# A change to a kernel

A Trainium2 kernel in Tile. Each change is traced through the code before it is run; then its result is given, and at the end why.

## The inputs

From the reference program:

~~~python
D_MODEL = 1024
BATCH = 1
SEQ = 256
DEPTH = 2
CHUNK = 64
Q_BLOCK = 128
MLA_HEADS = 8
Q_LORA = 384
KV_LORA = 256
QK_NOPE = 64
QK_ROPE = 32
V_HEAD = 64
ROPE_THETA = 10000.0
MLSTM_HEADS = 8
MLSTM_HEAD_DIM = 64
MLSTM_W = MLSTM_HEADS * MLSTM_HEAD_DIM
MLSTM_CONV = 4
D_FF = 2816
FFN_CONV = 3
MLA_W = MLA_HEADS * V_HEAD
IN_SIZES = (Q_LORA, KV_LORA, QK_ROPE,
            MLSTM_W, MLSTM_W, MLSTM_W, MLSTM_W,
            MLSTM_HEADS, MLSTM_HEADS,
            D_MODEL, D_MODEL)
IN_COLS = sum(IN_SIZES)
DEPTH_2 = 1
GRID_W = 64
CTX_LEN = 256
HEAD_DIM = D_MODEL // 16
A_HEADS = 4
B_HEADS = 4
C_HEADS = 8
A_WIDTH = A_HEADS * HEAD_DIM
B_WIDTH = B_HEADS * HEAD_DIM
C_WIDTH = C_HEADS * HEAD_DIM
MIX_WIDTH = A_WIDTH + B_WIDTH + C_WIDTH
HGRN_CHUNK = 16
HGRN_F_FLOOR = 1e-20
RWKV_W_RANK = 64
RWKV_A_RANK = 64
RWKV_G_RANK = 128
RWKV_LN_EPS = 64e-5
NA_WIN_ROWS = 8
NA_WIN_COLS = 16
NA_COL_BLOCK = 16
NA_KEY_COLS = NA_COL_BLOCK + NA_WIN_COLS
N_GROUPS = 4
D_EXPERT = 512
def setup_inputs(seed=0):
    out = dict(first_inputs(seed))
    for name, value in second_inputs(seed + 1).items():
        if name != "x":
            out[name + "_2"] = value
    return out
def setup_inputs(seed=0):
    import zlib
    import numpy as np
    out = dict(_drawn_inputs(seed))
    spreads = {}
    factors = {'norm_mix_w': 7.831,
     'q_norm_w': 8.0,
     'kv_norm_w': 8.0,
     'mlstm_conv_b': 23.409,
     'mlstm_head_norm_w': 8.0,
     'norm_ffn_w': 5.479,
     'ffn_conv_b': 5.765,
     'norm1_gain_2': 8.0,
     'norm2_gain_2': 40.008,
     'b_ada_2': 3.024,
     'hgrn_gn_gain_2': 64.0,
     'rwkv_w_up_2': 28.832,
     'rwkv_a0_2': 8.0,
     'rwkv_kk_scale_2': 200.0,
     'rwkv_k_a_2': 8.0,
     'rwkv_ln_gain_2': 200.0,
     'rwkv_ln_bias_2': 200.0,
     'na_q_gain_2': 64.0,
     'na_k_gain_2': 64.0,
     'na_rpb_2': 200.0,
     'b_router_group_2': 64.0,
     'b_router_expert_2': 64.0,
     'ctx_2': 4.313,
     'c_ctx_2': 6.004,
     'rwkv_w0_2': 8.0}
    for name, (base, spread) in spreads.items():
        noise = np.random.default_rng([zlib.crc32(name.encode()), seed]).standard_normal(out[name].shape)
        drawn = base * np.exp(spread * noise) if base else spread * noise
        out[name] = jnp.asarray(drawn.astype(out[name].dtype))
    for name, factor in factors.items():
        out[name] = (out[name] * factor).astype(out[name].dtype)
    return out
~~~

## The kernel

This version passes the check below. Parts that the changes do not touch are left out, as marked.

~~~python
import math
from contextlib import ExitStack, contextmanager, nullcontext
import numpy as np
import concourse.bass as bass
import concourse.tile as tile
from concourse import bass_isa, mybir
from concourse._compat import with_exitstack
F32 = mybir.dt.float32
F32R = mybir.dt.float32r
BF16 = mybir.dt.bfloat16
I32 = mybir.dt.int32
AF = mybir.ActivationFunctionType
OP = mybir.AluOpType
AX = mybir.AxisListType
PSUM = bass.MemoryType.PSUM
P = 128
T = 256
NEG = -1.0e30
PSUM_BUFS = {"d": 2, "a": 3, "y": 2, "f": 1}
RK_FIRST = (0, 4)
CX_RAW, CX_RATE = 4, 0.8
NA_AHEAD, NA_STEP = 2, 2
EW = {"ew0": 3, "ew1": 6, "ew2": 1}
SLOTS = ["ew0"] * 3 + ["hhi", "hlo", "late"] + ["ew1"] * 6 + ["raw"] * 3 + ["parts"] * 3 + ["ctx", "two", "ew2"]
OUT_RATES = (0.4, 1.0, 1.0, 0.5)
CX_AT = 3
HG, MID_FIRST, MID_BUFS, RK_SECOND = "fy", 3, 4, (3, 0)
# ... lines 28 to 36 left out
class Blocks:
    def __init__(self):
        self.flat, self.at, self.n = [], {}, 0
    def add(self, name, *parts):
        a = np.concatenate([np.ascontiguousarray(x) for p in parts for x in p], axis=1)
        assert a.dtype == np.float32
        self.at[name] = (self.n, a.shape[1])
        for c in range(0, a.shape[1], 2048):
            x = a[:, c : c + 2048]
            self.flat.append(x.ravel())
            self.n += x.size
    def array(self):
        return np.concatenate(self.flat)
def _tblk(w, cols=None, n=P):
    w = w if cols is None else w[:, cols]
    K, C = w.shape
    return [w[k * P : k * P + P, c : c + n] for c in range(0, C, n) for k in range(K // P)]
# ... lines 54 to 57 left out
def _ffn_order():
    seq, j = [], 0
    for g, n in enumerate(FFN_GROUPS):
# ... lines 61 to 67 left out
class Vecs:
    def __init__(self):
        self.parts, self.at, self.n = [], {}, 0
    def add(self, name, a):
        a = np.asarray(a, np.float32)
        if a.ndim == 1:
            a = a[:, None]
        if a.shape[0] < P:
            a = np.concatenate([a, np.zeros((P - a.shape[0], a.shape[1]), np.float32)])
        self.at[name] = (self.n, a.shape[1])
        self.parts.append(a)
        self.n += a.shape[1]
    def array(self):
        return np.ascontiguousarray(np.concatenate(self.parts, axis=1))
def _lat_cols():
    o = np.cumsum([0, 384, 256, 32, 512, 512, 512, 512, 8, 8, 1024, 1024])
    r = lambda i: list(range(o[i], o[i + 1]))
    z = lambda n: [-1] * n
# ... lines 86 to 95 stand in the diff
    c = Vecs()
    c.add("ident", np.eye(P))
    blk = np.zeros((P, P))
    blk[:64, :64] = 1
    blk[64:, 64:] = 1
    c.add("blk", blk)
    reset = np.ones((P, T))
    reset[:, ::64] = 0
    c.add("reset", reset)
    a, c = c, Vecs()
    inv = (np.float32(10000.0) ** (-np.arange(16, dtype=np.float32) / np.float32(16))).astype(np.float32)
    c.add("inv", np.tile(inv, 8))
    c.add("sgn", np.tile(np.repeat([-1.0, 1.0], 16), 4))
    rep = np.zeros((P, P))
    for p in range(64, 128):
# ... lines 111 to 122 stand in the diff
def _consts2():
    c = Vecs()
    t = np.arange(P)
    q = np.arange(T)
    invq = (np.float32(10000.0) ** (-np.arange(16, dtype=np.float32) / np.float32(16))).astype(np.float32)
    ang = np.concatenate([(q // 64).astype(np.float32)[:, None] * invq, (q % 64).astype(np.float32)[:, None] * invq], axis=1)
    c.add("nacos", np.tile(np.cos(ang).T, (4, 1)))
    c.add("nasin", np.tile(np.concatenate([-np.sin(ang).T, np.sin(ang).T]), (2, 1)))
    perm = np.zeros((P, P))
    perm[t, t ^ 32] = 1
    c.add("perm", perm)
# ... lines 134 to 138 left out
    c.add("down8", np.tile(8 - np.arange(8.0), (P, 1)))
    c.add("count32", np.tile(1 + np.arange(32.0), (P, 1)))
    e, c = c, Vecs()
    s, u = np.arange(64)[:, None], np.arange(64)[None, :]
# ... lines 143 to 148 left out
        same = s // (2 * b) == u // (2 * b)
# ... lines 150 to 153 left out
    qc, kc = t[:, None] % 64, np.arange(64)[None, :]
    w0 = np.clip(qc - 8, 0, 48)
    c.add("nawin", np.where((kc >= w0) & (kc < w0 + 16), 0.0, NEG))
    return k, r, e, n, c
def prep(inputs):
# ... lines 159 to 167 left out
    r = lambda i: np.arange(o[i], o[i + 1])
    first = np.cumsum((0,) + FFN_GROUPS)
    ffn = np.arange(5632).reshape(2, 22, P).transpose(1, 0, 2).reshape(-1)
    for l in range(2):
        s = str(l)
        win = np.concatenate([f["w_in"][l], np.zeros((1024, 1), np.float32)], axis=1)
        w.add("lat" + s, _by_rows(_tblk(win, np.array(_lat_cols()))))
# ... lines 175 to 187 left out
        v.add("qn" + s, _cols(f["q_norm_w"][l]))
        v.add("kvn" + s, _cols(f["kv_norm_w"][l]))
        v.add("cw" + s, np.concatenate([_cols(f["mlstm_conv_w"][l][j]) for j in range(4)], axis=1))
        v.add("cb" + s, _cols(f["mlstm_conv_b"][l]))
        gb = np.zeros((P, 1), np.float32)
# ... lines 193 to 227 left out
    v.add("nk", np.tile(g["na_k_gain"][0], 2))
    a["wup2"] = np.concatenate([g["rwkv_w_up"][0].reshape(P, 256), g["rwkv_a_up"][0].reshape(P, 256), g["rwkv_g_up"][0]], axis=1)
    rp = np.zeros((8, 15, 127), np.float32)
    rp[:, :, 48:79] = g["na_rpb"][0]
    st = rp.strides
# ... lines 233 to 250 left out
        self.pos, self.raw, self.c, self.b = 0, None, -1, -1
# ... lines 252 to 267 left out
class Net:
    def __init__(self, ctx, tc, A, vat, cat, out, dbg=None):
# ... lines 270 to 275 left out
        self.cp, self.ap, self.wp = pool("cp"), pool("ap"), pool("wp")
        self.pp = pool("pp", space=PSUM)
# ... lines 278 to 280 left out
        self.ones = self.cp.tile([P, P], F32, name="ones")
# ... lines 282 to 298 left out
    def tick(self):
        for e in list(self.bg):
            e[2] += e[1]
            while e[2] >= 1:
                e[2] -= 1
                if next(e[0], self) is self:
                    self.bg.remove(e)
                    break
# ... lines 307 to 309 left out
    def V(self, name, j=0, n=1):
        o, _ = self.vat[name]
        return self.vec[:, o + j : o + j + n]
    def C(self, name):
        g, o, n = self.cat[name]
        return self.kon[g][:, o : o + n]
    def uid(self, s):
        self.n += 1
        return f"{s}_{self.n}"
    def ps(self, tag):
        return self.pp.tile([P, 512], F32, tag=tag, bufs=PSUM_BUFS[tag], name=self.uid(tag))
    def tmp(self, cols, tag, dt=F32, bufs=2, rows=P):
        name = self.uid(tag)
        if cols in self.BUFS and rows == P:
            tag, bufs = f"t{cols}", self.BUFS[cols]
        return self.tp.tile([rows, cols], dt, tag=tag, bufs=bufs, name=name)
# ... lines 326 to 330 left out
        at = self.last.get(what)
        f = []
        with self.tc.issue_after(at) if at is not None and what in self.order else nullcontext():
            yield f
        self.last[what] = f[0].ins
    def load(self, src, pool=None, bufs=3):
        n = src.shape[-1]
        raw = (pool or self.wp).tile([P, 2048], F32, tag="raw", bufs=bufs, name=self.uid("raw"))
# ... lines 339 to 343 left out
        hi = self.wp.tile([P, 1024], F32R, tag="hi", bufs=3, name=self.uid("hi"))
# ... lines 345 to 351 left out
    def split(self, hi, lo, src, eng=None):
        self.nc.scalar.copy(hi, src)
        (eng or self.nc.vector).tensor_tensor(lo, src, hi.bitcast(F32), OP.subtract)
    def pair(self, pool, n, tag, bufs=1):
        return tuple(pool.tile([P, n, T], F32R, tag=tag + s, bufs=bufs, name=self.uid(tag + s)) for s in ("hi", "lo"))
    @staticmethod
    def parts(h, ks):
        return [(h[0][:, k, :], h[1][:, k, :]) for k in ks]
    def mm3(self, out, st, h, first=True, last=True):
# ... lines 361 to 367 left out
    def mm3n(self, outs, st, h, width, shared=True, first=True, last=True):
# ... lines 369 to 377 left out
    def proj(self, st, h, n=2):
        ps = self.ps("d")
        for c in range(n):
            self.mm3(ps[:, c * T : c * T + T], st, h)
        return ps
    def proj_steps(self, st, h, n=2):
        ps = self.ps("d")
# ... lines 385 to 390 left out
        ps = [self.ps("d") for _ in range(2)]
# ... lines 392 to 399 left out
        nc.scalar.activation(th, t, AF.Tanh, scale=0.5)
# ... lines 401 to 403 left out
    def ada(self, src, c, bias, mod, parts, pool=None):
        nc = self.nc
        for s in parts:
            for q in range(4 * s, 4 * s + 4):
                raw = self.load(src[q], pool, 3 if pool is None else CX_RAW)
# ... lines 409 to 415 left out
    def pin(self):
        self.tc.keep_in_program_order(self.nc.scalar.preload_act_table_set("natural_log_exp_and_others"))
    def rstd(self, out, ss, d, eps=None, pin=True):
        nc = self.nc
        if pin:
            self.pin()
        nc.scalar.activation(out, ss, AF.Ln, bias=(eps or self.eps6)[: out.shape[0]], scale=1.0 / d)
        nc.scalar.activation(out, out, AF.Exp, scale=-0.5)
    def two(self, tag=None):
        self.twos += 1
        return self.np.tile([P, 2, T], F32, tag=tag or ("twoa", "twob")[self.twos % 2], bufs=2, name=self.uid("two"))
# ... lines 427 to 442 left out
        ps = self.ps("f")
        self.sumsq(ps[:, :T], x, adds)
        r = self.sp.tile([P, T], F32, tag="rstd", name=self.uid("rstd"))
        self.rstd(r, ps[:, :T], 1024)
        return r
    def scaled(self, x, r, gain, shift):
        nc = self.nc
        hhi, hlo = self.pair(self.ap, 8, "h")
        for k in range(8):
# ... lines 452 to 455 left out
            a = nc.scalar.activation(hhi[:, k, :], t, AF.Identity, bias=shift[:, k : k + 1])
            if k == 0:
                self.normed = a.ins
            b = nc.vector.scalar_tensor_tensor(hlo[:, k, :], t, shift[:, k : k + 1], hhi[:, k, :].bitcast(F32), OP.add, OP.subtract)
        self.normed_v = b.ins
        return self.parts((hhi, hlo), range(8))
    def norm_mod(self, x, norm, scale, shift, adds=True):
        gain = self.np.tile([P, 8], F32, tag="gain", name=self.uid("gain"))
        self.nc.vector.scalar_tensor_tensor(gain, scale, 1.0, norm, OP.add, OP.mult)
        return self.scaled(x, self.rstd_x(x, adds), gain, shift)
    def norms(self, x, norm, scale, shift):
        nc, w = self.nc, self.V("fnw", 0, 8)
        gain, w2 = (self.np.tile([P, 8], F32, tag=t, name=self.uid(t)) for t in ("gain", "gw"))
        nc.vector.scalar_tensor_tensor(gain, scale, 1.0, norm, OP.add, OP.mult)
# ... lines 470 to 474 left out
        ps, pw = self.ps("f"), self.ps("a")
        self.sumsq(ps[:, :T], x, weighted=(pw[:, :T], w2))
        r, r2 = self.sp.tile([P, T], F32, tag="rstd", name=self.uid("rstd")), self.tmp(T, "rstd2")
        self.rstd(r2, pw[:, :T], 1024, eps2)
        self.rstd(r, ps[:, :T], 1024, pin=False)
# ... lines 480 to 483 left out
    def transpose(self, out, in_):
        k = in_.shape[0]
        self.nc.tensor.transpose(out, in_, self.C("ident")[:k, :k])
    def rope_tables(self, pool):
        nc = self.nc
        pi = self.tmp(T, "rpi", I32)
        nc.sync.dma_start(pi, self.A["pos"].to_broadcast([P, T]))
        ang, n, r = (self.tmp(T, "rp" + s) for s in "abc")
        nc.vector.tensor_copy(ang, pi)
        nc.vector.tensor_scalar(ang, ang, self.C("inv"), None, OP.mult)
        magic = 12582912.0
        nc.vector.tensor_scalar(n, ang, 1.0 / (2 * math.pi), magic, OP.mult, OP.add)
        nc.vector.tensor_scalar(n, n, magic, None, OP.subtract)
# ... lines 497 to 504 left out
        self.sin, self.cos, self.cs = (pool.tile([P, T], F32, name="rope" + s) for s in ("sin", "cos", "cs"))
        nc.scalar.activation(self.sin, r, AF.Sin)
        nc.vector.tensor_scalar(self.sin, self.sin, self.C("sgn"), None, OP.mult)
# ... lines 508 to 510 left out
        nc.scalar.activation(self.cos, n, AF.Sin)
        nc.vector.tensor_copy(self.cs[64:96, :], self.cos[64:96, :])
        nc.vector.tensor_copy(self.cs[96:128, :], self.sin[96:128, :])
    def mixer(self, l, mp, x, mod):
        nc = self.nc
        s = str(l)
        mt = lambda shape, name, dt=F32, tag=None: mp.tile([P] + shape, dt, tag=tag or name, name=self.uid(name))
        v2 = lambda ap: ap.rearrange("p (a t) -> p a t", a=2)
        h = self.norm_mod(x, self.V("nmix" + s, 0, 8), mod[:, 8:16], mod[:, 0:8])
        self.tick()
        if l == 0:
# ... lines 522 to 585 stand in the diff
            st = Stream(self, "cv" + s)
            cw = self.tmp(40, "cwh")
            nc.vector.tensor_scalar(cw, self.V("cw" + s, 0, 40), 0.5, None, OP.mult)
            for i in range(4):
                ps = self.proj(st, h)
                for c in range(2):
                    j = 2 * i + c
                    acc = self.tmp(T, "cacc")
                    src = ps[:, c * T : c * T + T]
                    nc.scalar.activation(acc, src, AF.Identity, bias=cw[:, 32 + j : 33 + j], scale=cw[:, 24 + j : 25 + j])
                    for d in (1, 2, 3):
# ... lines 597 to 602 left out
            for c in range(2):
                ps = self.ps("d")
                self.mm3n([ps[:, :T], ps[:, T:]], st, h, T)
                nc.scalar.copy(vm[:, :, c * T : c * T + T], v2(ps))
# ... lines 607 to 610 left out
        nc.scalar.activation(e1, e1, AF.Exp)
        nc.scalar.activation(e1, e1, AF.Ln, bias=self.one[:8])
        nc.vector.tensor_scalar(lf, gf, 0.0, None, OP.min)
        nc.vector.tensor_tensor(lf, lf, e1, OP.subtract)
        b = self.tmp(T, "bcum", bufs=1, rows=8)
        nc.vector.tensor_tensor_scan(b, self.C("reset")[:8], lf, 0.0, OP.mult, OP.add)
        ap = gi
        nc.vector.tensor_tensor(ap, gi, b, OP.subtract)
        cm = self.tmp(T, "cm", bufs=1, rows=8)
        nc.vector.tensor_tensor_scan(cm, self.C("resetn")[:8], ap, 0.0, OP.add, OP.max)
# ... lines 621 to 630 left out
        nc.vector.tensor_tensor(ch(nm), ch(cm), sml[:, 0:4].unsqueeze(2).to_broadcast([8, 4, 64]), OP.max)
        nc.vector.scalar_tensor_tensor(ng, nm, -1.0, b, OP.mult, OP.subtract)
# ... lines 633 to 635 left out
        nc.vector.memset(off, NEG)
# ... lines 637 to 641 left out
        for c in range(4):
            nc.vector.tensor_tensor(ch(rr[:, c * T : c * T + T]), ch(ap), ov[:, c, :].unsqueeze(2).to_broadcast([8, 4, 64]),
                                    OP.add)
        pm = self.ps("a")
        for k in range(2):
            for i in range(2):
                self.transpose(pm[:, (2 * k + i) * 8 : (2 * k + i) * 8 + 8], mrow[:, k * T + i * P : k * T + i * P + P])
        mcol = mt([2, 2, 8], "mcol")
        nc.vector.tensor_copy(mcol, pm[:, :32].rearrange("p (k i h) -> p k i h", k=2, i=2))
        guard = mt([2, 8], "guard")
        nc.scalar.activation(guard, mcol[:, 1], AF.Exp)
        conv = conv()
# ... lines 654 to 684 stand in the diff
        def gates():
            st = Stream(self, "gt" + s)
            for i in range(10):
                dst = sgo[:, 2 * i : 2 * i + 2, :] if i < 2 else sg[:, 2 * i - 4 : 2 * i - 2, :]
                nc.scalar.activation(dst, v2(self.proj(st, h)), AF.Tanh, scale=0.5)
                yield
        gates = gates()
        py = [self.ps("y") for _ in range(2)]
        den = mt([2, 8], "den")
        for hd in range(8):
            b0 = 64 * (hd % 2)
            pe = self.ps("a")
            for c in range(4):
                c0, nk = ((0, P), (P, T))[c // 2]
                nc.tensor.matmul(pe[64 * (c % 2) : 64 * (c % 2) + 64, c0 : c0 + nk], self.C("ident")[0:8, hd : hd + 1].to_broadcast([8, 64]),
                                 rr[:, c * T : c * T + nk], start=c < 2, stop=False, skip_group_check=True)
            for o in (0, 2 * P):
                nc.tensor.matmul(pe[:, o : o + P], self.identb, self.laterb, start=False, stop=True, skip_group_check=True)
            wgt = self.tmp(384, "wgt")
            nc.scalar.activation(wgt[:, :P], pe[:, :P], AF.Exp, bias=mcol[:, 0, 0, hd : hd + 1])
            nc.scalar.activation(wgt[:, P:], pe[:, P : 3 * P], AF.Exp, bias=mcol[:, 0, 1, hd : hd + 1])
            ps = self.ps("a")
            for i, (c0, nk) in enumerate(((0, P), (P, T))):
                nc.tensor.matmul(ps[:, c0 : c0 + nk], qk[b0 : b0 + 64, hd // 2, i * P : i * P + P],
                                 qk[b0 : b0 + 64, 4 + hd // 2, :nk], start=True, stop=True, skip_group_check=True)
            e = self.tmp(384, "esm")
            for i, (c0, nk) in enumerate(((0, P), (P, T))):
                nc.vector.scalar_tensor_tensor(e[:, c0 : c0 + nk], ps[:, c0 : c0 + nk], 0.125, wgt[:, c0 : c0 + nk], OP.mult,
                                               OP.mult, accum_out=den[:, i, hd : hd + 1])
            next(gates, None)
            self.pv(py, e, vm, hd)
            self.tick()
        d2 = self.tmp(16, "den2")
        dv = d2.rearrange("p (a b) -> p a b", a=2)
# ... lines 719 to 725 stand in the diff
        for i, hm in enumerate(hms):
            nc.vector.tensor_tensor(v8(hm), v8(py[i]), d2[:, 8 * i : 8 * i + 8].unsqueeze(2).to_broadcast([P, 8, 64]), OP.mult)
            sq = self.tmp(512, "hsq")
            nc.scalar.activation(sq, hm, AF.Square)
            nc.vector.tensor_reduce(ss[:, 8 * i : 8 * i + 8], v8(sq), AX.X, OP.add)
        for _ in gates:
            pass
        self.rstd(ss, ss, 64)
        for i, hm in enumerate(hms):
            nc.vector.tensor_tensor(v8(hm), v8(hm), ss[:, 8 * i : 8 * i + 8].unsqueeze(2).to_broadcast([P, 8, 64]), OP.mult)
            for j in range(4):
                self.transpose(pt[j // 2][:, (j % 2) * T + i * P : (j % 2) * T + i * P + P], hm[:, j * P : j * P + P])
        hn = self.tmp(4, "hnh")
        nc.vector.tensor_scalar(hn, self.V("hn" + s, 0, 4), 0.5, None, OP.mult)
        for j in range(4):
            t = self.tmp(T, "hmt")
            nc.vector.scalar_tensor_tensor(t, sgo[:, j, :], 1.0, pt[j // 2][:, (j % 2) * T : (j % 2) * T + T], OP.add, OP.mult)
            nc.scalar.activation(ym[0][:, j, :], t, AF.Identity, scale=hn[:, j : j + 1])
            nc.vector.scalar_tensor_tensor(ym[1][:, j, :], t, hn[:, j : j + 1], ym[0][:, j, :].bitcast(F32), OP.mult, OP.subtract)
        m = self.pair(self.ap, 8, "h")
        yap, ymp = self.parts(ya, range(4)), self.parts(ym, range(4))
        st = Stream(self, "br" + s)
        for j in range(0, 8, 2):
            pa, pb = self.ps("d"), self.ps("d")
            for e in range(2):
                self.mm3(pa[:, e * T : e * T + T], st, yap)
                self.mm3(pb[:, e * T : e * T + T], st, ymp)
            ta, tb = self.tmp(512, "mga"), self.tmp(512, "mgb")
            fl = lambda ap: ap.rearrange("p a t -> p (a t)")
            nc.vector.scalar_tensor_tensor(ta, fl(sg[:, j : j + 2, :]), 1.0, pa, OP.add, OP.mult)
            nc.vector.scalar_tensor_tensor(tb, fl(sg[:, 8 + j : 10 + j, :]), 1.0, pb, OP.add, OP.mult)
            nc.vector.tensor_tensor(ta, ta, tb, OP.add)
            self.split(m[0][:, j : j + 2, :], m[1][:, j : j + 2, :], v2(ta))
            self.tick()
        gh = self.np.tile([P, 8], F32, tag="gh", name=self.uid("gh"))
        nc.vector.tensor_scalar(gh, mod[:, 16:24], 0.5, None, OP.mult)
        st = Stream(self, "wo" + s)
        mp_ = self.parts(m, range(8))
        for i in range(4):
            ps = self.proj(st, mp_)
# ... lines 766 to 768 left out
            self.tick()
    def pv(self, py, e, v, hd):
# ... lines 771 to 776 left out
        c = slice(hd * 64, hd * 64 + 64)
        k = dict(skip_group_check=True)
        nc.tensor.matmul(py[0][:, c], et[:, :P], v[:, 0, c], start=True, stop=True, **k)
        nc.tensor.matmul(py[1][:, c], et[:, P : 2 * P], v[:, 0, c], start=True, stop=False, **k)
        nc.tensor.matmul(py[1][:, c], et[:, 2 * P :], v[:, 1, c], start=False, stop=True, **k)
    def ffn(self, l, fp, x, mod, rk):
        nc = self.nc
        s = str(l)
        h = self.norm_mod(x, self.V("nffn" + s, 0, 8), mod[:, 32:40], mod[:, 24:32])
        if l == 0:
            with self.tc.issue_after(self.normed):
                self.cb2 = self.silu_row(self.A["c_l"])
        st = Stream(self, "ff" + s)
# ... lines 790 to 798 left out
        for op in _ffn_order():
            n += 1
            ps = new.pop(0) if new else self.ps("dy"[n // 2 % 2])
            if op[0] == "u":
# ... lines 803 to 806 left out
                for c in range(2):
# ... lines 808 to 810 left out
                    nc.scalar.activation(acc, src, AF.Identity, bias=self.V("fcb" + s, q), scale=self.V("fcw" + s, 88 + q))
                    for d in (1, 2):
                        nc.vector.scalar_tensor_tensor(acc[:, d:], src[:, : T - d], self.V("fcw" + s, (2 - d) * 44 + q), acc[:, d:],
# ... lines 814 to 818 left out
                hh, hl = (fp.tile([P, T], F32R, tag=n, bufs=9, name=self.uid(n)) for n in ("hidh", "hidl"))
                self.split(hh, hl, g, nc.gpsimd)
# ... lines 821 to 829 left out
            self.tick()
    def norm_heads(self, py, den, hi, lo, heads=slice(0, 8)):
        nc = self.nc
        h0, n = heads.start, heads.stop - heads.start
        vh = lambda ap: ap.rearrange("p (h v) -> p h v", h=n)
        rinv = self.tmp(16, "rinv")[:, : 2 * n].rearrange("p (a b) -> p a b", a=2)
        nc.vector.reciprocal(rinv, den[:, :, heads])
        pt = [self.ps("a") for _ in range(0, n, 4)]
        for i in range(2):
            yn = self.tmp(512, "yn")[:, : 64 * n]
            nc.vector.tensor_tensor(vh(yn), vh(py[i][:, 64 * h0 : 64 * (h0 + n)]), rinv[:, i].unsqueeze(2).to_broadcast([P, n, 64]), OP.mult)
            for j in range(n // 2):
                self.transpose(pt[j // 2][:, (j % 2) * T + i * P : (j % 2) * T + i * P + P], yn[:, j * P : j * P + P])
        for j, ps in enumerate(pt):
            c = slice(2 * j, min(2 * j + 2, n // 2))
            self.split(hi[:, c, :], lo[:, c, :], ps.rearrange("p (a t) -> p a t", a=2)[:, : c.stop - c.start, :])
    def setup(self):
        nc, A = self.nc, self.A
        t = lambda shape, name: self.ap.tile([P] + shape, F32, name=name)
# ... lines 849 to 857 left out
        t = lambda shape, name: lp.tile([P] + shape, F32, name=name)
        self.naK = t([4, T], "naK")
        self.naV = t([2, 512], "naV")
        nc.vector.memset(self.rkS, 0.0)
    def ada_of(self, parts, pool=None):
        A = self.A
        for p in parts:
            l, s = p // 6, (p % 6,)
            if l < 2:
                yield from self.ada(A["ada"][l], self.cb, self.V(f"adab{l}", 0, 48), self.mods[l], s, pool)
            else:
                yield from self.ada(A["ada2"], self.cb2, self.V("adab2", 0, 48), self.mod_l, s, pool)
    def first(self):
        nc, x = self.nc, self.x
# ... lines 872 to 877 stand in the diff
                    self.rope_tables(rp)
                for l in range(2):
                    self.part = 1
                    self.background(self.ada_of(ADA_PARTS[2 * l]), ADA_RATE[2 * l])
                    with self.pool(f"mix{l}") as mp, self.phase(f"m{l}", {256: 6, 384: 5, 512: 5}):
                        self.mixer(l, mp, x, self.mods[l])
                        self.drain()
                    self.dump(f"xmid{l}", x)
                    with self.pool(f"ffn{l}") as fp, self.pool(f"rkc{l}") as kp, self.phase(f"f{l}", {256: 8, 512: 4}):
                        self.consts("rk", kp)
# ... lines 888 to 891 left out
    def hgrn_gates(self, pres, lfs, ks):
        nc = self.nc
        parts = [self.tmp(512, "hga") for _ in pres]
        for f, a in zip(pres, parts):
            nc.scalar.activation(a, f, AF.Abs)
        self.pin()
        for a in parts:
            nc.scalar.activation(a, a, AF.Exp, scale=-1.0)
        for a in parts:
            nc.scalar.activation(a, a, AF.Ln, bias=self.one)
        for f, a, lf, k in zip(pres, parts, lfs, ks):
            nc.vector.scalar_tensor_tensor(lf, f, 0.0, a, OP.min, OP.subtract)
            nc.vector.tensor_tensor(a, lf, f, OP.subtract)
            nc.scalar.activation(k, a, AF.Exp)
            nc.vector.tensor_scalar(lf, lf, math.log(1e-20), None, OP.max)
    def na_norm(self, st, h, gain, out, rope, tag):
        nc = self.nc
        v2 = lambda ap: ap.rearrange("p (a t) -> p a t", a=2)
        sqs, qs, pss = [], [], []
        for _ in out:
            ps = (yield from self.proj_steps(st, h)) if rope else self.proj(st, h)
            sq = self.two("twoa").rearrange("p a t -> p (a t)") if rope else self.tmp(512, "nsq")
            nc.scalar.activation(sq, ps, AF.Square)
            pq = self.ps(tag)
            nc.tensor.matmul(pq, self.C("blk"), sq, start=True, stop=True)
            sqs.append(sq), qs.append(pq), pss.append(ps)
            if len(out) > 1:
                yield
        self.pin()
        for sq, pq in zip(sqs, qs):
            nc.scalar.activation(sq, pq, AF.Ln, bias=self.eps6, scale=1.0 / 64)
        for o, sq, ps in zip(out, sqs, pss):
            nc.scalar.activation(sq, sq, AF.Exp, scale=-0.5)
            if not rope:
                nc.vector.scalar_tensor_tensor(o, v2(ps), gain, v2(sq), OP.mult, OP.mult)
# ... lines 927 to 930 left out
            nc.tensor.matmul(pr, self.C("perm"), t, start=True, stop=True)
            n = o[0].shape[1] // T
            bc = lambda ap: ap.unsqueeze(1).to_broadcast([P, n, T])
            vn = lambda ap: ap.rearrange("p (a t) -> p a t", a=n)
            for i, q in enumerate(o):
                nc.vector.tensor_tensor(vn(q), vn(t[:, i * n * T : (i + 1) * n * T]), bc(self.C("nacos")), OP.mult)
            nc.vector.tensor_tensor(v2(t), v2(pr), self.C("nasin").unsqueeze(1).to_broadcast([P, 2, T]), OP.mult)
            for i, q in enumerate(o):
                nc.vector.tensor_tensor(q, q, t[:, i * n * T : (i + 1) * n * T], OP.add)
    def context(self, cxp, rp):
        nc, A = self.nc, self.A
        v2 = lambda ap: ap.rearrange("p (a t) -> p a t", a=2)
        with self.pool("cx") as cx, self.phase("c", {256: 6, 512: 5}):
# ... lines 944 to 948 left out
            for i, _ in enumerate(self.ada(A["ada2"], cc, self.V("adab2", 0, 48), self.mod_c, (0, 1), cx)):
# ... lines 950 to 996 left out
    def hgrn_ctx(self, cx, h, st):
# ... lines 998 to 1004 left out
        pv = self.ps("a")
# ... lines 1006 to 1020 left out
        ps = self.ps("a")
# ... lines 1022 to 1028 left out
    def rwkv(self, rp, j, m, lat):
        nc = self.nc
        v2 = lambda ap: ap.rearrange("p (a t) -> p a t", a=2)
        ti = lambda shape, tag, bufs=1: rp.tile([P] + shape, F32, tag=tag, bufs=bufs, name=self.uid(tag))
        bc2 = lambda ap: ap.unsqueeze(1).to_broadcast([P, 2, T])
        nk = 2 if lat else 1
        mk, mv = m[f"k{j}"], m[f"v{j}"]
        up = ti([3 * T] if lat else [2 * T], "up")
        nc.scalar.dma_start(up, self.A["wup2"][:, : 3 * T if lat else 2 * T])
        sq = self.tmp(T, "ksq")
        nc.scalar.activation(sq, mk, AF.Square, scale=self.V("kk_scale", j))
        ps = self.ps("a")
# ... lines 1041 to 1043 left out
        nc.scalar.activation(sq, sq, AF.Ln, scale=2.0**16)
        nc.scalar.activation(sq, sq, AF.Exp, scale=-0.5)
# ... lines 1046 to 1057 left out
        kt, at = ti([2, T], "kt"), ti([2, T], "at")
# ... lines 1059 to 1062 left out
        before = lambda d: slice(0, 64) if d == 0 else slice(1, 65)
# ... lines 1064 to 1068 left out
        for d in range(2):
            pa = self.ps("a")
# ... lines 1071 to 1082 left out
        nc.scalar.activation(cum, cum, AF.Exp, scale=-1.0)
# ... lines 1084 to 1094 left out
            kds = self.sp.tile([P, T], F32, tag="rstd", name=self.uid("kds"))
# ... lines 1096 to 1098 left out
        vn = ti([2, P], "vn")
        ps = self.ps("a")
# ... lines 1101 to 1120 left out
        for h2 in range(2):
            hs = slice(64 * h2, 64 * h2 + 64)
            sl = lambda t: t[:, 4 * h2 : 4 * h2 + 4, :].rearrange("p (a s) c -> p a s c", a=2)
            for src, kind in ((kt, 0), (at, 1)):
                ps = self.ps("a")
                for step in range(4):
                    for p in range(2):
                        d, c, r, tok = unit(step, p)
                        nc.tensor.matmul(ps[r, step * w : step * w + w], src[hs, d, tok], kr[hs, d, :, tok], start=True, stop=True,
                                         skip_group_check=True)
                pv = ps[:, : 4 * w].rearrange("p (a s c) -> p a s c", a=2, s=2)
# ... lines 1132 to 1188 left out
        for step in range(4):
# ... lines 1190 to 1198 left out
            if lat:
                pc = self.ps("a")
                for h2 in range(2):
                    hs = slice(64 * h2, 64 * h2 + 64)
                    for p in range(2):
                        d, c, r, tok = unit(step, p)
                        nc.tensor.matmul(pc[hs, p * 64 : p * 64 + 64], S[hs, d, j, :], kr[hs, d, 1, tok], start=True, stop=True,
                                         skip_group_check=True)
# ... lines 1207 to 1240 left out
        ps = self.ps("a")
        nc.tensor.matmul(ps[:, :T], self.C("blk"), y, start=True, stop=True)
        nc.vector.scalar_tensor_tensor(y, ps[:, :T], -1.0 / 64, y, OP.mult, OP.add)
        sq = self.tmp(T, "gsq")
        nc.scalar.activation(sq, y, AF.Square)
        ps = self.ps("a")
# ... lines 1247 to 1253 left out
        ps = self.ps("a")
        nc.tensor.matmul(ps[:, :T], self.C("blk"), b, start=True, stop=True)
        nc.vector.tensor_tensor(b, ps[:, :T], mv, OP.mult)
        ps = self.ps("a")
# ... lines 1258 to 1260 left out
        hi, lo = self.y_pair(2 + j)
# ... lines 1262 to 1264 left out
        st = Stream(self, "rk")
# ... lines 1266 to 1279 left out
        for j, at in enumerate(RK_SECOND):
# ... lines 1281 to 1285 left out
    def hgrn(self, h, m):
        nc = self.nc
        v2 = lambda ap: ap.rearrange("p (a t) -> p a t", a=2)
        a, b, c = (self.ew["ew0"].tile([P, 2048], F32, tag="ew", bufs=EW["ew0"], name=self.uid("hg")) for _ in range(3))
        Q = a.rearrange("p (d j h t) -> p d j h t", d=2, j=2, h=2)
        K, G = (b[:, 1024 * i : 1024 * i + 1024].rearrange("p (d j t) -> p d j t", d=2, j=2) for i in range(2))
# ... lines 1292 to 1295 left out
        st = Stream(self, "hg")
# ... lines 1297 to 1303 left out
        ps = self.proj(st, h)
# ... lines 1305 to 1314 left out
        ps = self.proj(st, h)
        z, th = self.tmp(512, "hz"), self.tmp(512, "hth")
        nc.scalar.activation(th, ps, AF.Tanh, scale=0.5)
# ... lines 1318 to 1323 left out
        V = [t.rearrange("p a (b c) -> p (a b) c", b=2) for t in (self.two("twoa"), v1)]
# ... lines 1325 to 1344 left out
        for lev in range(8):
# ... lines 1346 to 1354 left out
            pv = self.ps(HG[1])
# ... lines 1356 to 1390 left out
            for d in range(2):
                ps = self.ps(HG[1])
                for j in range(2):
                    q = Q[:, d, j, :, (1 - d) * P : (2 - d) * P]
                    nc.tensor.matmul(ps[:, j * T : j * T + T].rearrange("p (h t) -> p h t", h=2), keys[:, d, j], q, start=True, stop=True,
                                     skip_group_check=True)
# ... lines 1397 to 1413 left out
        sq = self.tmp(512, "hsq")
        nc.scalar.activation(v2(sq), od, AF.Square)
        ps = self.ps(HG[1])
# ... lines 1417 to 1424 left out
        q, k = ([self.y_tile(i, s, F32) for i in (4, 6, 7)] for s in ("hi", "lo"))
# ... lines 1426 to 1430 left out
        st = Stream(self, "na")
# ... lines 1432 to 1441 left out
    def neighbourhood(self, np_, m):
        nc = self.nc
        q, kl, vl = m["q"], m["k"], m["vl"]
        py = [self.ps("y") for _ in range(2)]
        den = np_.tile([P, 2, 8], F32, name="naden")
        def scores(hd):
            hs = slice(64 * (hd % 2), 64 * (hd % 2) + 64)
            bias = self.two("twoa").rearrange("p a t -> p (a t)")[:, :384].rearrange("p (x c) -> p x c", c=64)
            nc.sync.dma_start(bias, self.A["rpb"][:, hd * 384 : hd * 384 + 384].rearrange("p (x c) -> p x c", c=64))
            nc.gpsimd.tensor_tensor(bias, bias, self.C("nawin").unsqueeze(1).to_broadcast([P, 6, 64]), OP.add)
            for i in range(2):
                ps = self.ps("d")
                for n, k in enumerate((kl[hd // 2][hs], self.naK[hs, hd // 2, :])):
                    nc.tensor.matmul(ps[:, n * T : n * T + T], q[hd // 2][hs, i * P : i * P + P], k, start=True, stop=True,
                                     skip_group_check=True)
                s = self.tmp(512, "nas")
                b0 = 2 * (1 - i)
# ... lines 1459 to 1461 left out
                mx = self.tmp(1, "namx", bufs=4)
# ... lines 1463 to 1469 left out
        for hd, i in todo:
# ... lines 1471 to 1494 left out
    def y_pair(self, i):
        pair = [self.y_tile(i, s, F32R).rearrange("p (a t) -> p a t", t=T) for s in ("hi", "lo")]
# ... lines 1497 to 1501 left out
        st = Stream(self, name)
# ... lines 1503 to 1510 left out
    def middle(self):
        nc, x = self.nc, self.x
        self.ew = {"ew0": self.ectx.enter_context(self.pool("ew0"))}
        with self.pool("yp") as yp, self.pool("mid") as mp, self.phase("s", {256: 3, 512: MID_BUFS}):
            self.yp, self.Y = yp, {}
            rkl = ExitStack()
            rp = rkl.enter_context(self.pool("rkl", side="right"))
# ... lines 1518 to 1560 left out
        at = self.tmp(2, "foi", bufs=3)
# ... lines 1562 to 1572 left out
        ps = self.ps("a")[:, :36]
# ... lines 1574 to 1583 left out
        ps = self.ps("a")[:, :74].rearrange("p (i c) -> p i c", i=2)
# ... lines 1585 to 1611 left out
    def route(self, mp, lg):
# ... lines 1613 to 1643 left out
        ps = self.ps("a")
        nc.tensor.matmul(ps[:, 0:64], self.C("before"), mask.rearrange("p i e -> p (i e)"), start=True, stop=False, skip_group_check=True)
        nc.tensor.matmul(ps[:, 32:64], self.ones, mask[:, 0, :], start=False, stop=True, skip_group_check=True)
        nc.vector.scalar_tensor_tensor(pos, ps[:, :64].rearrange("p (i e) -> p i e", i=2), 1.0, mask, OP.add, OP.mult)
        ge, gs, e2, p1, p2, ew = t(4, "ge"), c("gs"), c("e2"), c("p1"), c("p2"), t(8, "ew")
# ... lines 1649 to 1662 left out
    def tokens(self, pool, xn, pos, comb, tags):
# ... lines 1664 to 1668 left out
        of = lambda i: sel[:, i].rearrange("p e j -> p (e j)")
        xe = pool.tile([P, 8, P], F32, tag=tags[3], name=self.uid("xe"))
        for q in range(2):
            ps = self.ps("a")
            for k in range(4):
                d = (4 * q + k) * P
                for i in range(2):
                    nc.tensor.matmul(ps[:, k * P : k * P + P], xn[:, i, d : d + P], of(i), start=i == 0, stop=i == 1,
                                     skip_group_check=True)
# ... lines 1678 to 1687 left out
        ps = self.ps("a")
# ... lines 1689 to 1692 left out
        for i in range(2):
            nc.tensor.matmul(ps[:, T : T + 1], sw[:, i * P : i * P + P], self.ones[:, 0:1], start=i == 0, stop=i == 1,
                             skip_group_check=True)
# ... lines 1696 to 1711 left out
            w = [tile(self.wp, 2048, tag="raw", bufs=3)]
        elif kind == "parts":
            w = [tile(self.wp, 1024, tag=t, bufs=3) for t in ("hi", "lo")]
        elif kind == "ctx":
            w = [tile(self.lp, 1024, tag=t) for t in ("naK", "naV")]
# ... lines 1717 to 1729 left out
    def experts(self, tokens, wgu, wdown, g2, following=lambda: None, last=False):
# ... lines 1731 to 1743 left out
        nc.scalar.activation(a, pg, AF.Tanh, scale=0.5)
# ... lines 1745 to 1751 left out
        py = [self.ps("y") for _ in range(2)]
# ... lines 1753 to 1845 left out
~~~

## The check

Each version is built for the chip and then run in the instruction-level simulator with its race detector on. The run must end, and the outputs must be finite and agree with the reference within bounds. A version can fail by a data race, a semaphore race, a deadlock, NaN or inf, wrong values, a read of memory that it has not written, or a refusal by the build. The simulator fills memory that was never written with NaN and refuses most reads of bytes that still belong to an earlier tile. Tile gives a tile its slot at its first write; tiles of one tag take their slots in the order in which the code first writes them, while other ready work may be reordered; a deadlock over slots is found when the kernel is built. The race detector takes semaphore waits and drains, with what follows from them, as order. Queue order serves between TensorE's matmuls and transposes, except in the row-tile case below; on another engine it does not order a compute instruction's write after an earlier compute instruction's read, whatever the distance. It also counts as data races, when nothing orders them, two engines on one PSUM bank and 32-partition quadrant, reads included; two matmuls from different row tiles of one tiling mode into one bank and quadrant; and two Pool instructions in which different Q7 cores both read or both write the same 16 partitions, the cores being counted from each operand's start partition. A wait on an engine's compute instruction covers its earlier compute instructions. Most reads of SBUF or PSUM bytes last written under another tensor's name are refused, padding included.

## Change 1, to the kernel above

~~~diff
--- before.py
+++ after.py
@@ -86,10 +86,8 @@
     kr = r(2)
     return r(0) + r(7) + z(24) + r(8) + z(24) + kr + kr[16:] + kr[:16] + r(1)
 def _uq_cols():
-    nope = [h * 96 + i for h in range(8) for i in range(64)]
-    rope = [h * 96 + 64 + i for h in range(8) for i in range(32)]
-    swap = [h * 96 + 64 + (i + 16) % 32 for h in range(8) for i in range(32)]
-    return nope + rope + swap
+    head = list(range(96)) + [64 + (i + 16) % 32 for i in range(32)]
+    return [h * 96 + i for h in range(8) for i in head]
 def _ukv_cols():
     return [h * 128 + i for h in range(8) for i in range(64)] + [h * 128 + 64 + i for h in range(8) for i in range(64)]
 def _consts():
@@ -111,12 +109,7 @@
         rep[p, p % 32 :: 32] = 1
     c.add("rep", rep)
     c.add("resetn", np.where(reset > 0, 0.0, NEG))
-    mq = np.zeros((P, P))
-    mq[::32, :64] = 1
-    c.add("mq", mq)
-    mk = np.zeros((P, 64))
-    mk[::32] = NEG
-    c.add("mk", mk)
+    c.add("mk", np.where(np.arange(P)[:, None] < 64, NEG, np.zeros((P, 64))))
     t = np.arange(P)
     c.add("later", np.where(t[None, :] > t[:, None], NEG, 0.0))
     return a, c
@@ -522,64 +515,64 @@
             with self.tc.issue_after(self.normed_v):
                 nc.vector.tensor_copy(self.identb, self.C("ident"))
                 nc.vector.tensor_copy(self.laterb, self.C("later"))
+                nc.vector.tensor_copy(self.maskb, self.C("mk"))
         st = Stream(self, "lat" + s)
-        lat = mp.tile([P, 16, T], F32R, tag="lat", name=self.uid("lat"))
-        cq, ckv = (lat[:, 0:3, :], lat[:, 3:6, :]), (lat[:, 6:8, :], lat[:, 8:10, :])
-        sskv = self.ps("f")
-        ssq = sskv[:, T : T + 4]
+        lat = mt([16, T], "lat")
+        cq, ckv = (tuple(lat[:, o + i * n : o + i * n + n, :].bitcast(F32R) for i in (0, 1)) for o, n in ((0, 3), (6, 2)))
+        raw = lat[:, 10:15, :]
         sqk = mt([8, T], "sqk", F32, "qk")
-        def latent(dst, j, ps, w, sq):
-            nc.scalar.activation(sq, ps, AF.Square)
-            nc.scalar.activation(dst[0][:, j, :], ps, AF.Identity, scale=w)
-            nc.vector.scalar_tensor_tensor(dst[1][:, j, :], ps, w, dst[0][:, j, :].bitcast(F32), OP.mult, OP.subtract)
+        pn = self.ps("f")
+        bcn = lambda ap, n: ap.unsqueeze(1).to_broadcast([ap.shape[0], n, T])
+        def latent(j, ps, w):
+            nc.scalar.activation(sqk[:, j, :], ps, AF.Square)
+            nc.scalar.activation(raw[:, j, :], ps, AF.Identity, scale=w)
+        def normed(dst, j, n, d):
+            for i in range(1, n):
+                nc.vector.tensor_tensor(sqk[:, j, :], sqk[:, j, :], sqk[:, j + i, :], OP.add)
+            o = pn[:, (j > 0) * T : (j > 0) * T + T]
+            nc.tensor.matmul(o, self.ones, sqk[:, j, :], start=True, stop=True, skip_group_check=True)
+            r = self.tmp(T, "rlat")
+            self.rstd(r, o, d)
+            x = raw[:, j : j + n, :]
+            nc.vector.tensor_tensor(x, x, bcn(r, n), OP.mult)
+            self.split(*dst, x)
         p0, p1 = self.proj4(st, h)
-        latent(cq, 0, p0[:, :T], self.V("qn" + s, 0), sqk[:, 0, :])
-        latent(cq, 1, p0[:, T:], self.V("qn" + s, 1), sqk[:, 1, :])
+        latent(0, p0[:, :T], self.V("qn" + s, 0))
+        latent(1, p0[:, T:], self.V("qn" + s, 1))
+        latent(2, p1[:, :T], self.V("qn" + s, 2))
         self.tick()
         gi, gf = self.tmp(T, "gi", bufs=1, rows=8), self.tmp(T, "gf", bufs=1, rows=8)
         nc.vector.tensor_scalar(gi, p1[0:8, T:], self.V("gb" + s)[0:8], None, OP.add)
         nc.vector.tensor_scalar(gf, p1[32:40, T:], self.V("gb" + s)[32:40], None, OP.add)
         krm = mt([T], "krm")
         nc.vector.tensor_tensor(krm[64:128, :], p1[64:128, T:], self.cs[64:128, :], OP.mult)
-        latent(cq, 2, p1[:, :T], self.V("qn" + s, 2), sqk[:, 2, :])
         self.tick()
+        normed(cq, 0, 3, 384)
         p2 = self.proj(st, h)
         for j in range(2):
-            latent(ckv, j, p2[:, j * T : j * T + T], self.V("kvn" + s, j), sqk[:, 3 + j, :])
+            latent(3 + j, p2[:, j * T : j * T + T], self.V("kvn" + s, j))
         self.tick()
+        normed(ckv, 3, 2, 256)
+        qf, kf, vn = mt([8, T], "qf"), mt([8, T], "kf"), mt([2, 512], "vn")
         pk = self.ps("a")
         nc.tensor.matmul(pk[:, :T], self.C("rep")[64:128, :], krm[64:128, :], start=True, stop=True)
-        krope = mt([T], "krope")
-        nc.scalar.copy(krope, pk[:, :T])
-        qn, qr, kn, vn = mt([4, T], "qn"), mt([2, T], "qr"), mt([4, T], "kn"), mt([2, 512], "vn")
+        nc.scalar.copy(kf[64:128], bcn(pk[64:128, :T], 8))
         cqp, ckvp = self.parts(cq, range(3)), self.parts(ckv, range(2))
         st = Stream(self, "uq" + s)
+        for b in range(4):
+            pq = v2(self.proj(st, cqp))
+            nc.scalar.copy(qf[0:64, 2 * b : 2 * b + 2, :], pq[0:64])
+            nc.vector.tensor_tensor(qf[64:128, 2 * b : 2 * b + 2, :], pq[64:128], bcn(self.cs[64:128, :], 2), OP.mult)
+            if b % 2:
+                self.tick()
         for b in range(2):
-            nc.scalar.copy(qn[:, 2 * b : 2 * b + 2, :], self.proj(st, cqp))
-        for i in range(2):
-            for j in range(5):
-                nc.tensor.matmul(ssq[:, 2 * (j // 3) + i : 2 * (j // 3) + i + 1], sqk[:, j, i * P : i * P + P],
-                                 self.ones[:, 0:1], start=j in (0, 3), stop=j in (2, 4), skip_group_check=True)
-        for j in range(2):
-            nc.tensor.matmul(sskv[:, :T], self.ones, sqk[:, 3 + j, :], start=j == 0, stop=j == 1)
-        rq, rkc, rkv = self.tmp(2, "rq"), self.tmp(2, "rkc"), mt([T], "rkv")
-        self.rstd(rq, ssq[:, 0:2], 384)
-        self.rstd(rkc, ssq[:, 2:4], 256, pin=False)
-        self.rstd(rkv, sskv[:, :T], 256, pin=False)
-        nc.vector.tensor_scalar(rq, rq, (64 + 32) ** -0.5, None, OP.mult)
-        pa, pb = self.proj(st, cqp), self.proj(st, cqp)
-        qt = self.tmp(512, "qt")
-        bc2 = lambda ap: ap.unsqueeze(1).to_broadcast([P, 2, T])
-        nc.vector.tensor_tensor(qr, v2(pa), bc2(self.cos), OP.mult)
-        nc.vector.tensor_tensor(v2(qt), v2(pb), bc2(self.sin), OP.mult)
-        nc.vector.tensor_tensor(qr, qr, v2(qt), OP.add)
-        self.tick()
-        for b in range(2):
-            nc.vector.tensor_tensor(kn[:, 2 * b : 2 * b + 2, :], v2(self.proj(st, ckvp)), bc2(rkv), OP.mult)
+            pq = v2(self.proj(st, ckvp))
+            nc.scalar.copy(kf[0:64, 4 * b : 4 * b + 4 : 2, :], pq[0:64])
+            nc.vector.tensor_copy(kf[0:64, 4 * b + 1 : 4 * b + 4 : 2, :], pq[64:128])
         pv = [self.ps("d") for _ in range(2)]
         self.mm3n(pv, st, ckvp, 512, False)
         for i in range(2):
-            nc.scalar.activation(vn[:, i, :], pv[i], AF.Identity, scale=rkc[:, i : i + 1])
+            nc.scalar.copy(vn[:, i, :], pv[i])
         self.tick()
         qk, vm = mt([8, T], "qk"), mt([2, 512], "vm")
         def conv():
@@ -654,31 +647,25 @@
         py = [self.ps("y") for _ in range(2)]
         msum = mt([2, 8], "msum")
         for hd in range(8):
-            b0, r0 = 64 * (hd % 2), 32 * (hd % 4)
             ps = self.ps("a")
             for i, (c0, nk) in enumerate(((0, P), (P, T))):
-                t = slice(i * P, i * P + P)
                 o = ps[:, c0 : c0 + nk]
-                nc.tensor.matmul(o, qn[b0 : b0 + 64, hd // 2, t], kn[b0 : b0 + 64, hd // 2, :nk], start=True, stop=False,
-                                 skip_group_check=True)
-                nc.tensor.matmul(o, qr[r0 : r0 + 32, hd // 4, t], krope[r0 : r0 + 32, :nk], start=False, stop=False,
-                                 skip_group_check=True)
-                nc.tensor.matmul(o[:, nk - 64 :], self.C("mq")[r0 : r0 + 1, :], self.C("mk")[r0 : r0 + 1, :], start=False, stop=True,
-                                 skip_group_check=True)
+                nc.tensor.matmul(o, qf[:, hd, i * P : i * P + P], kf[:, hd, :nk], start=True, stop=False, skip_group_check=True)
+                nc.tensor.matmul(o[:, nk - 64 :], self.identb, self.maskb, start=False, stop=True, skip_group_check=True)
             mx = self.tmp(2, "mx", bufs=4)
             nc.vector.tensor_reduce(mx[:, 0:1], ps[:, 0:P], AX.X, OP.max)
             nc.vector.tensor_reduce(mx[:, 1:2], ps[:, P : 3 * P], AX.X, OP.max)
-            nc.vector.scalar_tensor_tensor(mx, mx, -1.0, rq, OP.mult, OP.mult)
+            nc.vector.tensor_scalar(mx, mx, -((64 + 32) ** -0.5), None, OP.mult)
             e = self.tmp(384, "esm")
-            nc.scalar.activation(e[:, :P], ps[:, :P], AF.Exp, bias=mx[:, 0:1], scale=rq[:, 0:1], accum_out=msum[:, 0, hd : hd + 1])
-            nc.scalar.activation(e[:, P:], ps[:, P : 3 * P], AF.Exp, bias=mx[:, 1:2], scale=rq[:, 1:2],
-                                 accum_out=msum[:, 1, hd : hd + 1])
+            for i, c in enumerate((slice(0, P), slice(P, 3 * P))):
+                nc.scalar.activation(e[:, c], ps[:, c], AF.Exp, bias=mx[:, i : i + 1], scale=(64 + 32) ** -0.5,
+                                     accum_out=msum[:, i, hd : hd + 1])
             next(conv, None)
             self.pv(py, e, vn, hd)
             self.tick()
         for _ in conv:
             pass
-        ya = self.pair(mp, 4, "ya")
+        ya = tuple(mt([8, T], "ya", F32R, "kf")[:, 4 * i : 4 * i + 4, :] for i in (0, 1))
         self.norm_heads(py, msum, *ya)
         sgo = mt([4, T], "sgo", F32, "vn")
         sg = mp.tile([P, 16, T], F32, tag="lat", name=self.uid("sg"))
@@ -719,7 +706,7 @@
         nc.vector.scalar_tensor_tensor(dv, den, -1.0, den, OP.mult, OP.max)
         nc.vector.tensor_tensor(dv, dv, guard, OP.max)
         nc.vector.reciprocal(d2, d2)
-        ym = (mt([4, T], "ymh", F32R, "qn"), mt([4, T], "yml", F32R, "kn"))
+        ym = tuple(mt([8, T], "ym", F32R, "qf")[:, 4 * i : 4 * i + 4, :] for i in (0, 1))
         pt = [self.ps("a") for _ in range(2)]
         v8 = lambda ap: ap.rearrange("p (h v) -> p h v", h=8)
         hms, ss = [self.tmp(512, "yn") for _ in range(2)], self.tmp(16, "hss")
@@ -872,6 +859,7 @@
         with self.pool("cxm") as cxp, self.pool("cb") as self.cbp:
             with self.pool("rope") as rp:
                 self.identb, self.laterb = (rp.tile([P, P], BF16, name=n) for n in ("identb", "laterb"))
+                self.maskb = rp.tile([P, 64], BF16, name="maskb")
                 m = self.context(cxp, rp)
                 self.part = 1
                 with self.phase("r", {}):
~~~

### Trace

1. Hunks in order.
 - `_uq_cols`: columns per head, 64 nope, 32 rope, 32 swapped; still 8 × 128 = 1024.
 - `_consts`: `mq` goes; `mk` becomes [128, 64], NEG in rows 0..63.
 - `mixer`, l == 0: `self.maskb` copied from `mk`.
 - Latents: `lat` is F32 with F32R views; `raw` is blocks 10..14; `pn` in PSUM tag "f"; `normed` scales before the up-projections.
 - `qf`, `kf` [128, 8, 256] replace `qn`, `qr`, `kn`, `krope`; `vn` copied unscaled.
 - Scores: one K=128 matmul plus an `identb`/`maskb` matmul; constant scale.
 - `ya` on tag "kf", `ym` on tag "qf".
 - `first`: `maskb` [128, 64] BF16 in pool "rope".

2. Does the new column order still give rope? Head h yields rows 0..63 nope, 64..95 rope, 96..127 swapped. `self.cs` has cos at 64:96 and signed sin at 96:128, so `qf[64:128]` holds rope·cos and swap·sin unsummed. `rep[p, p % 32 :: 32] = 1` for p from 64 to 127 makes each row m of `pk` equal krm[64 + m%32] + krm[96 + m%32], the finished rotated key. `kf[64:128]` therefore holds that key twice, and the dot product adds the two query halves against it. The sum equals the old one.

3. Does the mask keep its meaning? The old product put NEG on query rows 0..63 and the last 64 keys. The new `identb` transposed times `maskb` gives the rows of `maskb`, again NEG on rows 0..63. `np.where` of a [128,1] condition against (128,64) gives (128,64). In BF16, NEG is finite. For i=0 the `start=True` write covers columns 0..127 and the mask adds at 64..127; for i=1 the write covers 128..383 and the mask adds at 320..383. The second start clears the bank's bits but no data, as the Trainium skill's PSUM page states, and nothing accumulates on columns 0..127 afterwards.

4. Who writes `maskb` first? The copy at l == 0, under its own name, from the same constant group as `later`. Pool "rope" encloses `for l in range(2)`, so layer 1 reads live bytes.

5. The latents. `cq` is lat blocks 0..2 and 3..5, `ckv` 6..7 and 8..9, raw 10..14: all disjoint. `latent(j)` writes `sqk[:, j]` and `raw[:, j]` for j = 0..4. `normed(cq, 0, 3, 384)` adds squares 1 and 2 into 0 and multiplies by `self.ones`; `normed(ckv, 3, 2, 256)` adds 4 into 3. Every square is written before its sum. The squares are of the unweighted `ps`, while `raw` carries the weight, so `raw * r` is the normalised latent. The old factors `rq`, `rkv` and `rkc` are thereby absorbed, leaving 96^-0.5 in the maximum and in the Exp. The values agree.

6. Could `pn`, on the single slot of "f", block? It is first written in `normed(cq)` and last read by the Ln in `normed(ckv)`, with a `tick()` between. The second matmul reads only `sqk` and `self.ones`, which the background work does not write. Whether that work takes tag "f" is in left-out lines; no cycle follows from the printed ones.

7. Are the evacuations legal? `kf[64:128]` is a ScalarE copy of [64, 8, 256] from a step-0 PSUM view, 2048 elements per partition. For k, block 2b+c carries head 4b+2c on rows 0..63 and 4b+2c+1 on rows 64..127. ScalarE writes heads 4b, 4b+2; VectorE writes 4b+1, 4b+3 from partitions 64..127 to 0..63. For b=1 these are heads 4, 6 and 5, 7, so all eight are filled. The two engines read different quadrants of the bank. Each VectorE product has one PSUM input.

8. Tag reuse at the end of the first attention. The line is `ya = tuple(mt([8, T], "ya", F32R, "kf")[:, 4 * i : 4 * i + 4, :] for i in (0, 1))`. How many tiles does it make? The generator evaluates `mt(...)` anew at each trip: i=0 makes one [128, 8, 256] tile and keeps blocks 0..3; i=1 makes a second, with another `uid`, and keeps blocks 4..7. That differs from `cq`, where `lat` is made once and then sliced. So "kf" has three tiles: `kf`, ya0 and ya1.

9. How many slots has "kf"? `mt` passes no `bufs`, so the pool's default counts; the `pool` helper is left out. The mixer shares tags in pairs for space: `sqk` then `qk`, `vn` then `sgo`, `lat` then `sg`. Places needing more copies say so, as in `bufs=9` for `hidh`. All this fits a default of one slot, the reading taken here.

10. Running `norm_heads(py, msum, *ya)` with one slot: `self.split(hi[:, c, :], lo[:, c, :], ...)`. The first half, `nc.scalar.copy(hi, src)`, is ya0's first write; it takes the slot once the last score matmul has read `kf`. The second half, `tensor_tensor(lo, src, hi.bitcast(F32), OP.subtract)`, is ya1's first write and needs the slot. ya0 is released only after all its accessors, and one is this very instruction, since it reads `hi`. It thus waits for a release that waits for itself. The later `self.mm3(pa..., st, yap)` also reads both halves. Reordering other work cannot free the slot.

11. Does `ym` do the same? `mt([8, T], "ym", F32R, "qf")` is likewise inside the generator. `nc.scalar.activation(ym[0][:, j, :], ...)` takes the slot, and the next `scalar_tensor_tensor` writes `ym[1]` while reading `ym[0]`: a second cycle of the same form, behind the first.

12. Space: with one slot each, `krope`, `qn`, `qr`, `kn`, `rkv` and the old `ya` took 20 KiB per partition, against 16 KiB for `qf` and `kf`; `maskb` adds little. No refusal for space is indicated.

13. Weighing: the arithmetic, mask, quadrants and lifetimes close. The self-wait on tag "kf" holds on every schedule if the mixer pool has one slot per tag, and slot deadlocks are found when the kernel is built. The remaining doubt is that unseen default. The forecast is a deadlock at ya1's first write, in layer 0.

Verdict before the run: it deadlocks (chance of passing: 6 in 100).

### Result

The version deadlocked.

~~~text
DeadlockException: Deadlock detected!
Tile ew_2408_15731 (needed by I-15733, InstDMACopy from kernel.py::1711) is waiting for a slot of tag 'naK' of pool 'left' (bufs=1); all of that tag's slots are held by naK_87.
Tile ew_2409_15732 (needed by I-15734, InstDMACopy from kernel.py::1711) is waiting for a slot of tag 'naV' of pool 'left' (bufs=1); all of that tag's slots are held by naV_88.
Tile ya_304_2107 (needed by I-2125, InstTensorTensor from kernel.py::347) is waiting for a slot of tag 'kf' of pool 'mix0' (bufs=1); all of that tag's slots are held by ya_303_2106.
Tile raw_482_3274 (needed by I-3275, InstDMACopy from kernel.py::333) is waiting for a slot of tag 'raw' of pool 'wp' (bufs=3); all of that tag's slots are held by raw_455_3072, raw_464_3139, raw_473_3206.
Tile ym_417_2836 (needed by I-2988, InstTensorScalarPtr from kernel.py::731) is waiting for a slot of tag 'qf' of pool 'mix0' (bufs=1); all of that tag's slots are held by ym_416_2835.
Tile d_453_3070 (needed by I-3078, InstMatmult from kernel.py::358) is waiting for a slot of tag 'd' of pool 'pp' (bufs=2); all of that tag's slots are held by d_444_3003, d_445_3004.
Tile hi_458_3102 (needed by I-3104, InstTensorCopy from kernel.py::341) is waiting for a slot of tag 'hi' of pool 'wp' (bufs=3); all of that tag's slots are held by hi_447_3007, hi_449_3035, hi_456_3074.
If the tiles on a line above must be live at the same time, raise bufs= for their tag or give some of them another tag.
  line 1829, in kernel: with tile.TileContext(nc) as tc, ExitStack() as ctx:
~~~

## Trying a fix

Steps 8 to 11 found it: I-2125 needs `ya_304_2107` on tag 'kf' (bufs=1), held by `ya_303_2106`; I-2988 needs `ym_417_2836` on 'qf', held by `ym_416_2835`. Each pair must be one tile, sliced afterwards, as `lat` is; a second slot would double the space.

~~~diff
--- before.py
+++ after.py
@@ -666,5 +666,6 @@
         for _ in conv:
             pass
-        ya = tuple(mt([8, T], "ya", F32R, "kf")[:, 4 * i : 4 * i + 4, :] for i in (0, 1))
+        yat = mt([8, T], "ya", F32R, "kf")
+        ya = (yat[:, 0:4, :], yat[:, 4:8, :])
         self.norm_heads(py, msum, *ya)
         sgo = mt([4, T], "sgo", F32, "vn")
@@ -707,5 +708,6 @@
         nc.vector.tensor_tensor(dv, dv, guard, OP.max)
         nc.vector.reciprocal(d2, d2)
-        ym = tuple(mt([8, T], "ym", F32R, "qf")[:, 4 * i : 4 * i + 4, :] for i in (0, 1))
+        ymt = mt([8, T], "ym", F32R, "qf")
+        ym = (ymt[:, 0:4, :], ymt[:, 4:8, :])
         pt = [self.ps("a") for _ in range(2)]
         v8 = lambda ap: ap.rearrange("p (h v) -> p h v", h=8)
~~~

Each tag now has two tiles in turn. `ya` waits only for the score matmuls on `kf`, and `ym` only for those on `qf`; blocks 0..3 and 4..7 hold the high and low parts, and each tile fills 8 KiB, the size of its slot. The other waits in the message likely follow from these two. What remains open is a race or a wrong value that the deadlock hid; the arithmetic as recounted agrees, so passing is likely. Chance of passing: 87 in 100.

The patched version was refused by the build.

~~~text
DOES NOT COMPILE: [INTERNAL_ERROR] [NCC_INLA001] Unhandled exception with message: === BIR verification failed ===
Reason: Instruction output is consumed by FP32r matmult I-1279 but is not rounded to FP32r
Instruction: I-1161
Opcode: Activation
Instruction Source: (Activation: I-1161)Source Kernel "kernel:"File "kernel.py",line 528
Output index: 0
Argument AP:
Access Pattern: [[4096,128],[1,256]]
Offset: 2560
Memory Location: {lat_131_1039}@SB<0,117792>(128x16384)#Internal DebugInfo: <lat_131_1039||[128, 16, 256]>
[cut]
~~~

### A second try, on top of the first

The deadlock is gone, and a fault that it hid now shows. The message, whose stack is cut, says that Activation I-1161 writes `lat_131_1039` unrounded although FP32r matmult I-1279 consumes it. Offset 2560 is 10 × 256, so the writer is the Activation of `latent` into `raw[:, 0, :]`, block 10 of `lat`. The up-projections read only blocks 0 to 9; the refusal thus goes by the tile. The change set it off with `raw = lat[:, 10:15, :]` in a tile viewed as F32R; the in-place product in `normed` also writes plain F32 there. Writing `raw` as F32R would round the value that `split` must divide. `raw` therefore needs its own F32 tile. Tag "qf" offers 8 KiB, unused until `raw` is finished, and `lat` can be F32R throughout.

~~~diff
--- before.py
+++ after.py
@@ -518,7 +518,7 @@
                 nc.vector.tensor_copy(self.maskb, self.C("mk"))
         st = Stream(self, "lat" + s)
-        lat = mt([16, T], "lat")
-        cq, ckv = (tuple(lat[:, o + i * n : o + i * n + n, :].bitcast(F32R) for i in (0, 1)) for o, n in ((0, 3), (6, 2)))
-        raw = lat[:, 10:15, :]
+        lat = mt([16, T], "lat", F32R)
+        cq, ckv = (tuple(lat[:, o + i * n : o + i * n + n, :] for i in (0, 1)) for o, n in ((0, 3), (6, 2)))
+        raw = mt([5, T], "raw", F32, "qf")
         sqk = mt([8, T], "sqk", F32, "qk")
         pn = self.ps("f")
~~~

Every printed write of `lat` now goes through an F32R output of `split`, and `raw` stays exact F32. The 5 KiB of `raw` fit the 8 KiB slot of "qf", so no space is added. The first write of `qf` now waits for the split of `ckv`, which needs nothing from `qf`, so no cycle forms. Tiles `ya` and `ym` have only F32R writers. A race or wrong value behind the refusal remains possible, though the arithmetic closes. Chance of passing: 86 in 100.

The patched version passed the check.

The run confirms both repairs together: the build accepts the version, and its values and ordering pass the check; it was not run on a chip. The patch cures both faults and keeps the change's purpose. Placing `raw` under "qf" adds one order: the first write of `qf` waits for the last use of `raw`, the split of `ckv`. One tile for each pair was a choice and not, as the first try says, a must: the deadlock message also names more slots or another tag. That try also left out, among what remained open, a refusal by the build.

## Why change 1 failed

Tiles of one tag that must be live together need as many slots of that tag as there are tiles; otherwise, as the deadlock message says, some of them need another tag. The kernel before the change was protected by separate tags: `pair` appends "hi" and "lo" for `ya`, and `ym` used "qn" and "kn".

The second rule comes from the build's verifier: an Activation's output written to a tile consumed by an FP32r matmul must be rounded to FP32r, and here it refused a write to block 10, although the parts handed to `mm3` and `mm3n` are blocks 0 to 9. The bodies of those two are left out, so that no matmul reads block 10 rests on the printed arguments. Before the change `lat` was an F32R tile, and `latent` wrote only the hi and lo halves into it. Views with `.bitcast(F32R)` on the blocks that are read did not cover the plain F32 writes to the others.

The repair makes one tile for each of `ya` and `ym` and slices it, so that hi and lo share one slot, and it keeps the unrounded latents in a tile apart from `lat`.

On a chip. The build stops while the instructions are being ordered, so no program exists and nothing reaches a chip.

The trace in hindsight. Steps 8 and 10 decided the first result: the generator makes two tiles, and the subtract that first writes the second reads the first. The message's bufs=1 settles the doubt in steps 9 and 13, where the default slot count rested on the left-out `pool` helper. Step 11's second cycle is confirmed too. The patched version has neither.

Step 5 holds in that the blocks of `lat` are disjoint, but it did not ask which element type the build requires of each write to a tile that feeds an F32R matmul. Step 7 asked whether evacuations are legal, and did not ask it of `raw`. The verifier refused there once the deadlock was gone, so the weighing in step 13 was incomplete.

Step 12's 20 KiB recounts as 1 + 4 + 2 + 4 + 1 + 8, and its 16 KiB as 8 + 8. Step 6 rested in part on left-out background work; the deadlock message lists no tile waiting on tag "f". The values argued in steps 2 to 5 agree with the reference within bounds in the patched version, where `raw` has its own tile.

To carry over. When a change makes several tiles under one tag, as a generator around a tile call does, count them against the slots of the tag, and check whether a use of an earlier tile is, or waits for, an instruction that touches a later one that has no free slot. When a tile feeds an F32R matmul, check the type of every write to that tile, also to blocks that the matmul does not read.
